# A change to a kernel

A Trainium2 kernel in raw Bass. Each change is traced through the code before it is run; then its result is given, and at the end why.

## The inputs

From the reference program:

~~~python
D_MODEL = 2048
BATCH = 1
SEQ = 256
DEPTH = 1
HEAD_DIM = 128
D_MIX = D_MODEL
GLA_HEADS = D_MIX // 2 // HEAD_DIM
GLA_DK = HEAD_DIM // 2
GLA_DV = HEAD_DIM
GLA_RANK = 16
GLA_TAU = 16.0
GLA_CHUNK = 64
FOX_HEADS = D_MIX // 4 // HEAD_DIM
FOX_BLOCK = 128
MEM_HEADS = 4
MEM_TOKENS = 256
N_OUT_HEADS = GLA_HEADS + FOX_HEADS + MEM_HEADS
D_FF = 4 * D_MODEL
EPS = 1e-6
N_MEM = 256
NSA_HEADS = 16
NSA_GROUPS = 4
NSA_HPG = NSA_HEADS // NSA_GROUPS
HEAD_DIM_2 = 64
NSA_WIDTH = NSA_HEADS * HEAD_DIM_2
KV_WIDTH = NSA_GROUPS * HEAD_DIM_2
CMP_LEN = 32
CMP_STRIDE = 16
CMP_HID = 2 * HEAD_DIM_2
SEL_BLK = 64
SEL_TOPN = 16
WIN = 512
Q_BLK = 128
FORCE_SCORE = 1e4
POOL_WINDOWS = (2, 4, 8, 16)
POOL_GROUPS = 4
POOL_WIDTH = D_MODEL // 2
POOL_GW = POOL_WIDTH // POOL_GROUPS
REL_BUCKETS = 32
REL_MAX_DIST = 2048
X_HEADS = 4
X_HEAD_DIM = 128
X_WIDTH = X_HEADS * X_HEAD_DIM
D_FF_2 = -(-8 * D_MODEL // (3 * 256)) * 256
_drawn_inputs = setup_inputs
def setup_inputs(seed=0):
    out = dict(first_inputs(seed))
    for name, value in second_inputs(seed + 1).items():
        if name != "x":
            out[name + "_2"] = value
    return out
def setup_inputs(seed=0):
    import zlib
    import numpy as np
    out = dict(_drawn_inputs(seed))
    spreads = {}
    factors = {'fox_q_norm_g': 8.0,
     'fox_k_norm_g': 8.0,
     'mem_norm_g': 6.809,
     'mem_q_norm_g': 8.0,
     'mem_k_norm_g': 8.0,
     'out_norm_g': 4.692,
     'mlp_norm_g': 2.924,
     'ln_ffn_post_2': 12.813,
     'cmp_pe_2': 16.68,
     'rel_bias_2': 7.553,
     'ln_mix_pre_2': 8.0,
     'ln_mix_post_2': 8.0,
     'ln_x_pre_2': 8.0,
     'ln_x_post_2': 8.0,
     'ln_mem_2': 8.0,
     'ln_ffn_pre_2': 3.119,
     'pool_scale_2': 8.0}
    for name, (base, spread) in spreads.items():
        noise = np.random.default_rng([zlib.crc32(name.encode()), seed]).standard_normal(out[name].shape)
        drawn = base * np.exp(spread * noise) if base else spread * noise
        out[name] = __import__('jax').numpy.asarray(drawn.astype(out[name].dtype))
    for name, factor in factors.items():
        out[name] = (out[name] * factor).astype(out[name].dtype)
    return out
~~~

## The kernel

This version passes the check below. Parts that the changes do not touch are left out, as marked.

~~~python
from contextlib import ExitStack
import numpy as np
import concourse.bass as bass
from concourse import mybir
F32 = mybir.dt.float32
F32R = mybir.dt.float32r
U32 = mybir.dt.uint32
ACT = mybir.ActivationFunctionType
ALU = mybir.AluOpType
AX = mybir.AxisListType.X
P = 128
S = 256
SB = S // P
D = 2048
KB = D // P
NT = 512
CK = 4
SLOTS = 4
EPS = 1e-6
NEG = -1e30
GLA_H, GLA_DK, GLA_DV, GLA_RANK, GLA_TAU = 8, 64, 128, 16, 16.0
HD = 128
# ... lines 23 to 32 left out
D_FF = 4 * D
# ... lines 34 to 47 left out
G_ATTN, G_MEM, G_MLP, G_MIX, G_X, G_MEM2, G_FFN, G_OUT = (16 * n for n in range(8))
B_GLA, G_FQ, G_FK, G_MQ, G_MK, G_POOL = 0, 4, 5, 6, 7, 8
# ... lines 50 to 80 left out
def hybrid_blocks_kernel(nc, a, c_base, c_bands, c_hot, out):
    es = ExitStack()
    with es:
        place = [1152]
        def sb(name, shape, dt=F32, at=None):
            size = 4 * int(np.prod(shape[1:]))
            if at is None:
                at = place[0]
                place[0] += (size + 31) // 32 * 32
            t = nc.alloc_sbuf_tensor_at(name, shape, dt, offset=at)
            spots[name] = at
            return t
        spots = {}
        def sem(name):
            return es.enter_context(nc.semaphore(name))
# ... lines 96 to 101 left out
        mix = sb("mix", [P, SB, D])
        proj_at = place[0]
        proj1 = sb("proj1", [P, SB, IN1], at=proj_at)
        proj2 = sb("proj2", [P, SB, IN2])
        xkv = sb("xkv", [P, SB, 1024])
        base_at = place[0]
        base = sb("base", [P, C_ALL])
        mkv = sb("mkv", [P, SB, 1024])
        gains = sb("gains", [P, P])
        gain_t = sb("gain_t", [P, P])
        gains2 = sb("gains2", [16, P])
        gain2_t = sb("gain2_t", [P, 16])
        fbias = sb("fbias", [4, 1])
        small = sb("small", [P, 256])
        stage_t = sb("stage_t", [P, 2, NT])
        ybuf = sb("ybuf", [P, SB, D], at=proj_at)
# ... lines 118 to 128 left out
        pt = sb("pt", [P, 8, 2, P], at=wa + 16384)
# ... lines 130 to 132 left out
        gqe = sb("gqe", [P, 2, 4, 2, P], at=wb + 8192)
        gke = sb("gke", [P, 2, 4, S], at=wb + 16384)
        att10 = sb("att10", [P, 8, P], at=wb + 24576)
        fox_o = sb("fox_o", [P, SB, 512], at=wb + 28672)
        gl = sb("gl", [P, 4, S], at=proj_at + 49408)
        gbt = sb("gbt", [P, 4, S], at=proj_at + 53504)
        fct = sb("fct", [4, 4, S], at=proj_at + 57600)
        squares = sb("squares", [P, SB, 512], at=spots["mix"])
        gz = sb("gz", [P, 4, S], at=spots["mix"] + 4096)
        head_junk = sb("head_junk", [P, 16, HD], at=spots["mix"])
        gqt = sb("gqt", [P, 4, S], at=spots["mix"] + 8192)
        gkt = sb("gkt", [P, 4, S], at=spots["mix"] + 12288)
        gw2 = sb("gw2", [GLA_RANK, 512], at=spots["stage_t"])
        gat = sb("gat", [GLA_RANK, S], at=spots["stage_t"] + 2048)
        g_ones = sb("g_ones", [P, S], at=spots["stage_t"] + 3072)
# ... lines 148 to 151 left out
        cmp_o = sb("cmp_o", [P, 8, S], at=spots["mix"] + 8192)
# ... lines 153 to 155 left out
        toep = sb("toep", [16, 512], at=proj_at + 2688)
# ... lines 157 to 168 left out
        probt = sb("probt", [P, 2, 1536], at=wb + 12288)
        diag = sb("diag", [P, 2, 8, P], at=wb + 24576)
# ... lines 171 to 175 left out
        ps_a = es.enter_context(nc.psum_tensor("ps_a", [P, 4 * NT], F32))
        ps_b = es.enter_context(nc.psum_tensor("ps_b", [P, 4 * NT], F32))
# ... lines 178 to 185 left out
        hi_done, lo_done, pe_half, evicted = sem("hi_done"), sem("lo_done"), sem("pe_half"), sem("evicted")
        ld = {n: sem(f"ld_{n}") for n in ("ident", "gains", "gains2", "base", "gw2", "hot", "rel",
                                          "toep", "flip", "cmp", "gain")}
# ... lines 189 to 191 left out
        dve_order, act_order, pool_order = sem("dve_order"), sem("act_order"), sem("pool_order")
        post_sq, post_var, post_std, post_done = sem("post_sq"), sem("post_var"), sem("post_std"), sem("post_done")
        a_tps, a_tsb = sem("att_tps"), sem("att_tsb")
        a_log, a_max, a_exp, a_pps, a_psb, a_o, a_out = (
            sem(n) for n in ("att_logits", "att_max", "att_exp", "att_pps", "att_psb", "att_o", "att_out"))
        hn = {n: sem("headnorm_" + n) for n in ("var", "std", "rstd", "rows")}
        gla = {n: sem("gla_" + n) for n in ("gaps", "gat", "zps", "z", "ln", "b", "d", "e", "q", "k", "zero",
                                            "tps", "tsb", "s", "att", "att0", "o", "out")}
        fx = {n: sem("fox_" + n) for n in ("z", "ln", "c")}
        gate_done, o_sq, o_var, o_std, o_rows = sem("gate_done"), sem("o_squares"), sem("o_var"), sem("o_std"), sem("o_rows")
        u_row_done, u_tps, u_hi, u_lo, d_add = sem("u_row"), sem("u_tps"), sem("u_hi"), sem("u_lo"), sem("down_added")
        ns = {n: sem("nsa_" + n) for n in ("rel", "tp", "tpsb", "flip", "bias", "dup", "t1", "t1s", "tk", "xpe", "t2", "t2s",
                                           "hid", "gelu", "hidr", "kv", "kvs", "log", "sub", "exp", "p", "pps", "psb",
                                           "oc", "cmp", "gate", "yps", "ysb", "pool", "pooled", "pool_hi", "vdup")}
        nb = {n: sem("branch_" + n) for n in ("logits", "max", "exp", "diag", "pt", "pts", "pv", "y", "hi", "lo")}
        merge_gate, y1_done = sem("merge_gate"), sem("y1_done")
        silu_done = sem("silu_done")
        stored = sem("stored")
        seg = {}
# ... lines 211 to 213 left out
        for name, tiles, chunks in (("memkv", 2, 4), ("xkv", 2, 4), ("in1", T1, 4), ("tail1", 1, 1), ("wout", 4, 4),
                                    ("mlp", 16, 8), ("in2", T2, 4), ("tail2", 1, 1), ("special", 4, 1), ("br", 8, 2),
                                    ("mixo", 4, 4), ("xq", 1, 4), ("xo", 4, 1), ("ffn", 11, 12)):
# ... lines 217 to 251 left out
            def linear(name, first, last, kchunks=4):
                c0 = seg[name][0]
                for t in range(first, last):
                    for k in range(kchunks):
                        load(c0 + t * kchunks + k, rows(w1[name], k * CK * P, CK * P, t * NT))
# ... lines 257 to 350 left out
        s_psq, s_pvar, s_pstd, s_prstd = (small[:, 88 + 2 * n:90 + 2 * n] for n in range(4))
# ... lines 352 to 354 left out
        s_oco = small[:, 192:224]
# ... lines 356 to 361 stand in the diff
            c = r * S if b else 2 * S + r * P
# ... lines 363 to 366 left out
        def pair_bank(x):
            return ps_a if x % 2 else ps_b
# ... lines 369 to 371 left out
        QUADS = {}
        at = 0
# ... lines 374 to 381 left out
        def opening(groups, halves, group, half_):
            group(0)
            for j in range(groups):
                if j + 1 < groups:
                    group(j + 1)
                for k in range(2 * j, 2 * j + 2):
                    if k < halves:
                        half_(k)
# ... lines 390 to 392 left out
        def _(act):
            order = [0]
            def link(ins):
                order[0] += 1
                ins.then_inc(act_order, 1)
                act.wait_ge(act_order, order[0])
            def copy(o, i):
                return nc.scalar.copy(o, i)
# ... lines 401 to 421 left out
            def evict(t, q_end, dst, n):
                act.wait_ge(pe_half, q_end)
                act.wait_ge(n_rstd, n + 1)
                for b in range(SB):
                    ins = nc.scalar.activation(dst(b), bank(2 * (t % 2) + b), ACT.Copy, scale=s_rstd[:, b:b + 1])
                ins.then_inc(evicted, 1)
            def post_squares(t, q_end):
                act.wait_ge(pe_half, q_end)
                if post_tile[0]:
                    act.wait_ge(post_sq, post_tile[0])
                for b in range(SB):
                    ins = nc.scalar.activation(junk[:, b * NT:(b + 1) * NT], bank(2 * (t % 2) + b), ACT.Square,
                                               accum_out=s_pp[:, 4 * b + post_tile[0] % 4:4 * b + post_tile[0] % 4 + 1])
                ins.then_inc(post_sq, 1)
                post_tile[0] += 1
            post_tile = [0]
            def linear(name, first, last, out_of=None, kchunks=4, opened=0):
# ... lines 439 to 441 left out
                for k in range(first * n, last * n):
                    if k >= opened:
                        hi(q0 + k, 0, chunk=c0 + k // 2)
                    if out_of is not None:
                        if (k + 1) % n == 0:
                            pend.append((k + 3, k // n))
# ... lines 448 to 455 stand in the diff
                    hi(q0 + k, 0, chunk=c0 + k // 2)
# ... lines 457 to 463 left out
            def square_sums(n):
# ... lines 465 to 474 left out
                for b in range(SB):
                    ins = nc.scalar.activation(junk[:], src[:, b], ACT.Square, accum_out=s_sq[:, b:b + 1])
                    if b == 0:
                        link(ins)
# ... lines 479 to 484 stand in the diff
                def group(j):
                    if j == 0 and free is not None:
                        act.wait_ge(pe_half, free)
                    for k in range(2 * j, 2 * j + 2):
                        b, kb = quad_dst(quads, k)
                        act.wait_ge(t_y, t0 + k + 1)
                        copy(xhi[:, kb:kb + 4, b * P:(b + 1) * P],
                             stage_t[:, (t0 + k) % 2].rearrange("p (k n) -> p k n", n=P)).then_inc(t_hi, 1)
# ... lines 493 to 502 stand in the diff
                return seg[names[names.index(name) + 1]][1]
            def post_norm(n):
                act.wait_ge(post_var, n + 1)
                nc.scalar.activation(s_pstd, s_pvar, ACT.Sqrt).then_inc(post_std, 1)
            def load_post_gain(name):
# ... lines 508 to 518 stand in the diff
            act.dma_start(fbias[:], a["fox_f_b"].rearrange("(r c) -> r c", c=1)).then_inc(ld["gw2"], 16)
# ... lines 520 to 539 left out
            def attn_rows(n, ps, q_scale, k_scale):
                act.wait_ge(a_tps, n + 1)
                nc.scalar.activation(qt[:].rearrange("p x s -> p (x s)"), ps[:, 0:1024], ACT.Copy, scale=q_scale)
                nc.scalar.activation(kt[:].rearrange("p x s -> p (x s)"), ps[:, 1024:2048], ACT.Copy, scale=k_scale
                                     ).then_inc(a_tsb, 1)
# ... lines 545 to 553 left out
            def probs(n, ps):
                act.wait_ge(a_pps, n + 1)
                copy(pt[:, 0:4], ps[:, 0:1024].rearrange("p (x k n) -> p x k n", k=2, n=P)).then_inc(a_psb, 1)
# ... lines 557 to 567 left out
            for l in range(8):
                act.wait_ge(gla["d"], l + 1)
                w = LEVELS_ALL[l]
# ... lines 571 to 609 stand in the diff
            def up_rows(g, i=None):
                more = 0 if i is None else i
                q = q0 + 8 if g == 0 else q0 + 16 + 16 * (g - 1)
                act.wait_ge(pe_half, q + more * 16)
# ... lines 614 to 691 left out
            def branch_exps(x):
                for t in range(2):
# ... lines 694 to 699 left out
                    ins.then_inc(nb["exp"], 1)
            branch_exps(0)
# ... lines 702 to 727 stand in the diff
            c0, q0, _ = seg["ffn"]
# ... lines 729 to 767 left out
            post_norm(2)
# ... lines 769 to 777 stand in the diff
            pool.wait_ge(hn["rstd"], 1)
            for n, v in enumerate(normed):
                for b in range(SB):
                    rows_ = v[:, b].rearrange("p (h d) -> p h d", d=HD)
# ... lines 782 to 790 stand in the diff
# ... lines 791 to 795 left out
# ... lines 796 to 801 stand in the diff
# ... lines 802 to 805 left out
                first = [t.rearrange("p x (m t) -> p (x m) t", t=2 * w)[:, :, 0:w] for t in (gke[:, l % 2], gkt[:], ge[:, l % 2])]
                G.tensor_tensor(*first, ALU.mult).then_inc(gla["k"], 1)
        @block.vector
        def _(dve):
            order = [0]
            V = nc.vector
            def link(ins):
                order[0] += 1
                ins.then_inc(dve_order, 1)
                dve.wait_ge(dve_order, order[0])
# ... lines 816 to 827 left out
            def q_end(name):
                names = list(seg)
                return seg[names[names.index(name) + 1]][1]
            def linear(name, first, last, evict=None, kchunks=4, opened=0):
# ... lines 832 to 834 left out
                for k in range(first * n, last * n):
                    if k >= opened:
                        lo(q0 + k, chunk=c0 + k // 2)
                    if evict is not None:
                        if (k + 1) % n == 0:
                            pend.append((k + 3, k // n))
                        if pend and pend[0][0] <= k:
# ... lines 842 to 850 stand in the diff
                    for b in range(SB):
                        ins = V.tensor_scalar(proj[:, b, col], bank(2 * ((t0 + t) % 2) + b), s_rstd[:, b:b + 1], None, ALU.mult)
                    ins.then_inc(evicted, 1)
# ... lines 854 to 876 left out
            def tail(name, n, before, proj, c1):
# ... lines 878 to 886 left out
                ins.then_inc(evicted, 1)
            def row_scale(n):
                dve.wait_ge(n_sq, n + 1)
                V.tensor_scalar(s_var, s_sq, 1.0 / D, EPS, ALU.mult, ALU.add).then_inc(n_var, 1)
# ... lines 891 to 897 stand in the diff
                    for k in range(2 * j, 2 * j + 2):
                        b, kb = quad_dst(quads, k)
                        dve.wait_ge(t_ps, t0 + k + 1)
                        if t0 + k >= 2:
                            dve.wait_ge(t_lo, t0 + k - 1)
                        ps = bank(4 + (t0 + k + 2) % 4)
                        if gain is None:
                            ins = V.tensor_copy(stage_t[:, (t0 + k) % 2], ps)
                        else:
                            ins = V.tensor_tensor(stage_t[:, (t0 + k) % 2].rearrange("p (k n) -> p k n", n=P),
# ... lines 908 to 913 stand in the diff
# ... lines 914 to 916 left out
# ... lines 917 to 927 stand in the diff
                    dve.wait_ge(ld["gain"], 16 * (n + 1))
                    for b in range(SB):
                        ins = V.tensor_tensor(ybuf[:, b, t * NT:(t + 1) * NT], bank(2 * (tile % 2) + b),
# ... lines 931 to 947 stand in the diff
            V.tensor_scalar(gain2_t[:, G_FQ:G_FQ + 3:2], gain2_t[:, G_FQ:G_FQ + 3:2], HD ** -0.5, None, ALU.mult).then_inc(gain_sb, 1)
# ... lines 949 to 1035 left out
            dve.wait_ge(ld["base"], 16)
            link(V.tensor_scalar(s_diag, s_diag, GLA_DK ** -0.5, None, ALU.mult))
            for b in range(SB):
                ins = V.tensor_tensor(att[:].rearrange("p (x b t) n -> p x b t n", b=SB, t=2)[:, :, b],
# ... lines 1040 to 1051 stand in the diff
                for t in range(2):
# ... lines 1053 to 1084 left out
            def probs(n, ps):
                dve.wait_ge(a_pps, n + 1)
                V.tensor_copy(pt[:, 4:8], ps[:, 1024:2048].rearrange("p (x k n) -> p x k n", k=2, n=P)).then_inc(a_psb, 1)
                dve.wait_ge(a_exp, n + 1)
                link(V.reciprocal(s_co, s_sum))
# ... lines 1090 to 1094 left out
            for l in range(8):
# ... lines 1096 to 1104 left out
                if l == 6:
                    dve.wait_ge(a_o, 1)
                    dve.wait_ge(o_sq, 1)
                    V.tensor_copy(fox_o[:].rearrange("p b (h d) -> p h b d", d=HD),
                                  ps_a[:, 0:1024].rearrange("p (h b d) -> p h b d", b=SB, d=HD)).then_inc(a_out, 1)
            scores(7)
            maxima(1, ps_a, False)
# ... lines 1112 to 1128 stand in the diff
                    elif n < 12:
                        src, g = fox_o[:, b, (n - 8) * HD:(n - 7) * HD], FG + (n - 8) * HD
                    else:
                        src, g = ps_a[:, (2 * (n - 12) + b) * HD:(2 * (n - 12) + b + 1) * HD], MG + (n - 12) * HD
# ... lines 1133 to 1141 stand in the diff
                        ins = V.tensor_tensor(dst[:, b, t * NT:(t + 1) * NT], dst[:, b, t * NT:(t + 1) * NT],
                                              bank(2 * (tile % 2) + b), ALU.add)
                    ins.then_inc(sem_, 1)
                return evict
# ... lines 1146 to 1159 stand in the diff
                dve.wait_ge(u_hi, base_ + g + 1 + more)
# ... lines 1161 to 1163 left out
            def down_add(dst, t, q, i=None, per=16, first=False, n0=0, banks=2):
                dve.wait_ge(pe_half, q + (0 if i is None else i * per))
                if n0 or i is not None:
                    dve.wait_ge(d_add, n0 + (0 if i is None else i * 4))
                for b in range(SB):
                    ps = bank(banks + 2 * (t % 2) + b)
                    d = dst[:, b, t * NT:(t + 1) * NT]
                    ins = V.tensor_copy(d, ps) if first else V.tensor_tensor(d, d, ps, ALU.add)
                ins.then_inc(d_add, 1)
# ... lines 1173 to 1193 left out
            for k in range(16):
# ... lines 1195 to 1200 left out
                    up_lo(ng - 1)
# ... lines 1202 to 1210 stand in the diff
                for b in range(SB):
# ... lines 1212 to 1271 left out
            V.tensor_tensor(yt[:], ps_a[:, :].rearrange("p (x s) -> p x s", s=S),
                            gain2_t[:, G_POOL:G_POOL + 8].unsqueeze(2).to_broadcast([P, 8, S]), ALU.mult).then_inc(ns["pooled"], 1)
            dve.wait_ge(ns["pps"], 1)
            V.tensor_copy(pct[:].rearrange("p b x n -> p (b x n)"), bank(5)).then_inc(ns["psb"], 1)
            dve.wait_ge(ns["oc"], 1)
# ... lines 1277 to 1283 stand in the diff
                        for b in range(SB):
# ... lines 1285 to 1291 left out
            def weights(x):
# ... lines 1293 to 1295 left out
                for t in range(2):
                    gv = gates[:, :, 3 * (2 * x + t) + 1:3 * (2 * x + t) + 3].rearrange("p b r -> p r b")
                    co = s_bco[:, y + 4 * t:y + 4 * t + 4].rearrange("p (r b) -> p r b", r=2)
                    ins = V.tensor_tensor(co, co, gv, ALU.mult)
                link(ins)
# ... lines 1301 to 1312 stand in the diff
            branch_maxima(0)
# ... lines 1314 to 1319 left out
            V.tensor_tensor(xlo[:, 8:16], yt[:], xhi[:, 8:16].bitcast(F32), ALU.subtract).then_inc(nb["lo"], 1)
            dve.wait_ge(merge_gate, 2)
            def merge(t, tile):
# ... lines 1323 to 1331 left out
                if br == 1:
                    dve.wait_ge(evicted, tile + 1)
                    for b in range(SB):
# ... lines 1335 to 1345 stand in the diff
            dve.wait_ge(a_o, 3)
            for b in range(SB):
                ins = V.tensor_tensor(mix[:, b, 0:512].rearrange("p (h d) -> p h d", d=HD),
                                      ps_b[:, 0:1024].rearrange("p (h b d) -> p h b d", b=SB, d=HD)[:, :, b],
# ... lines 1350 to 1357 stand in the diff
            ng = D_FF2 // NT
# ... lines 1359 to 1414 left out
            times_gain(1)
# ... lines 1416 to 1422 stand in the diff
            def half(q, banks, kbs, first, last, cols=NT, i=None, halves=0, xh=None, xl=None):
# ... lines 1424 to 1441 left out
            def tile(name, t, kchunks=4, kb0=0, i=None, tiles=0, halves=0, tt=None):
                c0, q0, t0 = seg[name]
                g = t0 + t
                free(g, i, tiles)
                n = 2 * kchunks
                for k in range(n):
                    half(q0 + t * n + k, (2 * (g % 2), 2 * (g % 2) + 1), (kb0 + 2 * k, kb0 + 2 * k + 1), k == 0, k == n - 1,
                         i=i, halves=halves)
# ... lines 1450 to 1462 left out
                def group(j):
                    ready(j)
                    for k in range(2 * j, 2 * j + 2):
                        b, kb = quad_dst(quads, k)
                        if t0 + k >= 4:
                            pe.wait_ge(t_y, t0 + k - 3)
                        o = bank(4 + (t0 + k + 2) % 4)
                        for m in range(4):
                            ins = nc.tensor.transpose(o[:, m * P:(m + 1) * P], src[:, b, (kb + m) * P:(kb + m + 1) * P], ident)
                        ins.then_inc(t_ps, 1)
                def first_half(k):
                    g, per = (tile0 + k // 4, 4) if name == "br" else (tile0, halves)
# ... lines 1475 to 1492 left out
            tile("memkv", 1)
            enter("n1", "xkv", mem_rows[:, 1], loaded(1))
            tile("xkv", 1)
# ... lines 1496 to 1604 left out
            logits(ps_a, 1, False)
# ... lines 1606 to 1619 stand in the diff
                if n >= 4:
# ... lines 1621 to 1626 stand in the diff
            def up_tile(q, i=None, per=0, banks=(0, 1), between=None):
# ... lines 1628 to 1752 left out
            for x in range(8):
                if x < 7:
# ... lines 1755 to 1777 stand in the diff
            tile("br", 0, 2, 0)
            pe.wait_ge(nb["lo"], 9)
            for t in range(1, 8):
                tile("br", t, 2, 8 * (t % 2))
            enter("y1", "mixo", mix, lambda j: pe.wait_ge(y1_done, j + 1))
            for t in range(1, 4):
                tile("mixo", t)
# ... lines 1785 to 1792 left out
                tile("xo", t, 1)
# ... lines 1794 to 1846 left out
~~~

## The check

Each version is built for the chip and then run in the instruction-level simulator with its race detector on. The run must end, and the outputs must be finite and agree with the reference within bounds. A version can fail by a data race, a semaphore race, a deadlock, NaN or inf, wrong values, a read of memory that it has not written, or a refusal by the build. The simulator fills memory that was never written with NaN and refuses most reads of bytes that still belong to an earlier tile. The race detector takes semaphore waits and drains, with what follows from them, as order. Queue order serves between TensorE's matmuls and transposes, except in the row-tile case below; on another engine it does not order a compute instruction's write after an earlier compute instruction's read, whatever the distance. It also counts as data races, when nothing orders them, two engines on one PSUM bank and 32-partition quadrant, reads included; two matmuls from different row tiles of one tiling mode into one bank and quadrant; and two Pool instructions in which different Q7 cores both read or both write the same 16 partitions, the cores being counted from each operand's start partition. A wait on an engine's compute instruction covers its earlier compute instructions. Most reads of SBUF or PSUM bytes last written under another tensor's name are refused, padding included.

## Change 1, to the kernel above

~~~diff
--- before.py
+++ after.py
@@ -356,6 +356,9 @@
         s_oss, s_ostd, s_orstd = small[:, 96:128], small[:, 128:160], small[:, 160:192]
         s_cmax, s_csum, s_cinv = small[:, 96:128], small[:, 128:160], small[:, 160:192]
         s_bmax, s_bneg, s_bsum, s_bco = (small[:, 96 + 16 * n:112 + 16 * n] for n in range(4))
+        O_PARTS = (slice(0, 12), slice(12, 16))
+        def by_head(v):
+            return v.rearrange("p (b h) -> p b h", b=SB)
         def branch_row(x, t, r, b):
             return 8 * (x % 2) + 4 * t + 2 * r + b
         def branch_prob(x, t, r, b):
@@ -448,8 +451,10 @@
                         if pend and pend[0][0] <= k:
                             _, t = pend.pop(0)
                             out_of(t, t0 + t, q0 + (t + 1) * n)
-                for _, t in pend:
-                    out_of(t, t0 + t, q0 + (t + 1) * n)
+                def rest():
+                    for _, t in pend:
+                        out_of(t, t0 + t, q0 + (t + 1) * n)
+                return rest
             def looped(name, pairs):
                 c0, q0, _ = seg[name]
                 for k in range(8, 16):
@@ -479,6 +484,10 @@
                 ins.then_inc(n_sq, 1)
                 act.wait_ge(n_var, n + 1)
                 nc.scalar.activation(s_std, s_var, ACT.Sqrt).then_inc(n_std, 1)
+            def ahead_of(name):
+                c0, q0, _ = seg[name]
+                for k in range(2):
+                    hi(q0 + k, 0, chunk=c0)
             def enter(quads, name, free=None, halves=8, first=None):
                 c0, q0, _ = seg[name]
                 t0, n = QUADS[quads]
@@ -493,10 +502,13 @@
                 def ahead(k):
                     if k + 4 < halves:
                         hi(q0 + k + 4, 0, chunk=c0 + (k + 4) // 2)
-                for k in range(min(4, halves)):
-                    hi(q0 + k, 0, chunk=c0 + k // 2)
+                if halves > 2:
+                    for k in range(3):
+                        hi(q0 + k, 0, chunk=c0 + k // 2)
                 if first is not None:
                     first()
+                if halves > 2:
+                    hi(q0 + 3, 0, chunk=c0 + 1)
                 opening(n // 2, halves, group, ahead)
             def q_end(name):
                 names = list(seg)
@@ -508,11 +520,11 @@
                 act.dma_start(post_gain[:], a[name][0:1, :].to_broadcast([P, D])).then_inc(ld["gain"], 16)
             enter("n0", "memkv")
             square_sums(0)
-            linear("memkv", 0, 2, lambda t, tile, q: evict(tile, q, lambda b: mkv[:, b, t * NT:(t + 1) * NT], 0), opened=8)
-            enter("n1", "xkv", q_end("memkv"))
+            rest = linear("memkv", 0, 2, lambda t, tile, q: evict(tile, q, lambda b: mkv[:, b, t * NT:(t + 1) * NT], 0), opened=8)
+            enter("n1", "xkv", q_end("memkv"), first=rest)
             square_sums(1)
-            linear("xkv", 0, 2, lambda t, tile, q: evict(tile, q, lambda b: xkv[:, b, t * NT:(t + 1) * NT], 1), opened=8)
-            enter("n2", "in1", q_end("xkv"))
+            rest = linear("xkv", 0, 2, lambda t, tile, q: evict(tile, q, lambda b: xkv[:, b, t * NT:(t + 1) * NT], 1), opened=8)
+            enter("n2", "in1", q_end("xkv"), first=rest)
             square_sums(2)
             c0, q0, _ = seg["in1"]
             act.dma_start(gw2[:], a["gla_a_w2"]).then_inc(ld["gw2"], 16)
@@ -571,39 +583,41 @@
                 v = ge[:, l % 2].rearrange("p x (m t) -> p (x m) t", t=2 * w)
                 nc.scalar.activation(v[:, :, w:], v[:, :, w:], ACT.Exp, scale=1.0 / GLA_TAU)
                 nc.scalar.activation(v[:, :, 0:w], v[:, :, 0:w], ACT.Exp, scale=-1.0 / GLA_TAU).then_inc(gla["e"], 1)
-                if l == 3:
+                if l == 4:
                     exps(0, True)
                 if l == 5:
                     probs(0, ps_a)
                 if l == 6:
                     act.wait_ge(a_o, 1)
                     head_squares(4, lambda hh, b: ps_a[:, (2 * hh + b) * HD:(2 * hh + b + 1) * HD], 8)
-            attn_rows(1, ps_a, gain2_t[:, G_MQ:G_MQ + 1], gain2_t[:, G_MK:G_MK + 1])
             act.wait_ge(evicted, seg["wout"][2])
             nc.scalar.activation(proj1[:, :, GG:GG + 1024], proj1[:, :, GG:GG + 1024], ACT.Silu).then_inc(gate_done, 1)
             nc.scalar.activation(proj1[:, :, FG:FG + 512], proj1[:, :, FG:FG + 512], ACT.Sigmoid).then_inc(gate_done, 1)
             nc.scalar.activation(proj1[:, :, MG:MG + 512], proj1[:, :, MG:MG + 512], ACT.Sigmoid).then_inc(gate_done, 1)
+            attn_rows(1, ps_a, gain2_t[:, G_MQ:G_MQ + 1], gain2_t[:, G_MK:G_MK + 1])
             exps(1, False, ps_a)
+            probs(1, ps_a)
             act.wait_ge(gla["o"], 1)
             head_squares(8, lambda hh, b: ps_b[:, b * 1024 + hh * HD:b * 1024 + (hh + 1) * HD], 0)
-            probs(1, ps_a)
+            def head_std(n):
+                act.wait_ge(o_var, n + 1)
+                c = O_PARTS[n]
+                nc.scalar.activation(by_head(s_ostd)[:, :, c], by_head(s_oss)[:, :, c], ACT.Sqrt).then_inc(o_std, 1)
+            head_std(0)
             act.wait_ge(a_o, 2)
             head_squares(4, lambda hh, b: ps_a[:, (2 * hh + b) * HD:(2 * hh + b + 1) * HD], 12)
-            act.wait_ge(o_var, 1)
-            nc.scalar.activation(s_ostd, s_oss, ACT.Sqrt).then_inc(o_std, 1)
-            act.wait_ge(o_rows, 1)
+            head_std(1)
             enter("o", "wout")
             act.wait_ge(t_hi, sum(QUADS["o"]))
             act.dma_start(hot[:], c_hot).then_inc(ld["hot"], 16)
             act.dma_start(relt[0:32, :], a["rel_bias_2"].rearrange("h b -> b h"), allow_slow_non_contiguous=True).then_inc(ld["rel"], 16)
-            linear("wout", 0, 2, opened=8)
             act.wait_ge(ns["tpsb"], 1)
             act.dma_start(toep_dram, toep[:]).then_inc(ld["toep"], 16)
-            linear("wout", 2, 3)
-            act.wait_ge(ld["toep"], 16)
+            linear("wout", 1, 2)
             for hh in range(NSA_H):
+                act.wait_ge(ld["toep"], 16)
                 act.dma_start(flip[:, hh], bass.AP(toep_dram.tensor, hh * 512, [[1, P], [1, S]])).then_inc(ld["flip"], 16)
-            linear("wout", 3, 4)
+            linear("wout", 2, 4)
             enter("n3", "mlp", q_end("wout"))
             square_sums(3)
             c0, q0, _ = seg["mlp"]
@@ -702,26 +716,28 @@
             for x in range(8):
                 if x < 7:
                     branch_exps(x + 1)
-                act.wait_ge(nb["pt"], x + 1)
-                copy(probt[:, x % 2, 0:1024], pair_bank(x)[:, 0:1024]).then_inc(nb["pts"], 1)
+                for r in range(2):
+                    act.wait_ge(nb["pt"], 2 * x + r + 1)
+                    copy(probt[:, x % 2, r * 768:r * 768 + 512], pair_bank(x)[:, r * 512:(r + 1) * 512]).then_inc(nb["pts"], 1)
                 act.wait_ge(nb["y"], x + 1)
                 copy(xhi[:, x], stage_t[:, x % 2, 0:S]).then_inc(nb["hi"], 1)
             linear("br", 0, 2, kchunks=2)
             linear("br", 2, 8, kchunks=2)
             enter("y1", "mixo", q_end("br"))
             load_post_gain("ln_mix_post_2")
-            linear("mixo", 0, 4, lambda t, tile, q: post_squares(tile, q), opened=8)
-            enter("n5", "xq", q_end("mixo"), first=lambda: post_norm(0))
+            rest = linear("mixo", 0, 4, lambda t, tile, q: post_squares(tile, q), opened=8)
+            enter("n5", "xq", q_end("mixo"), first=lambda: (rest(), post_norm(0)))
             act.wait_ge(post_done, 8)
             load_post_gain("ln_x_post_2")
             square_sums(5)
             evict(seg["xq"][2], q_end("xq"), lambda b: qx[:, b], 5)
+            ahead_of("xo")
             attn_rows(2, ps_b, HD ** -0.5, 1.0)
             exps(2, False, ps_b)
             probs(2, ps_b)
             enter("xo", "xo", q_end("xq"), halves=2)
-            linear("xo", 0, 4, lambda t, tile, q: post_squares(tile, q), kchunks=1, opened=2)
-            enter("n6", "ffn", q_end("xo"), first=lambda: post_norm(1))
+            rest_xo = linear("xo", 0, 4, lambda t, tile, q: post_squares(tile, q), kchunks=1, opened=2)
+            enter("n6", "ffn", q_end("xo"), first=lambda: (rest_xo(), post_norm(1)))
             square_sums(6)
             act.wait_ge(post_done, 16)
             load_post_gain("ln_ffn_post_2")
@@ -769,9 +785,12 @@
         @block.gpsimd
         def _(pool):
             for n, (rows_, src) in enumerate(((mem_rows[:, 0], "mem"), (mem_rows[:, 1], "mem_2"), (h, "x"))):
+                if n:
+                    pool.wait_ge(pe_half, 6 * n - 5)
                 for j in range(4):
                     c = slice(j * NT, (j + 1) * NT)
                     pool.dma_start(rows_[:, :, c], a[src][0].rearrange("(b p) d -> p b d", p=P)[:, :, c]).then_inc(norm_loaded[n][j], 16)
+            pool.wait_ge(pe_half, 16)
             pool.dma_start(base[:, P:], c_base[:, P:]).then_inc(ld["base"], 16)
             G = nc.gpsimd
             normed = (mkv[:, :, 0:512], proj1[:, :, FQ:FQ + 512], proj1[:, :, FK:FK + 512], proj1[:, :, MQ:MQ + 512])
@@ -782,9 +801,6 @@
                     ins = G.tensor_tensor(rows_, rows_, s_hrstd[:, 8 * n + 4 * b:8 * n + 4 * b + 4].unsqueeze(2).to_broadcast([P, 4, HD]), ALU.mult)
             ins.then_inc(hn["rows"], 1)
             pool.wait_ge(pe_half, seg["wout"][1])
-            G.memset(gke[:], 0.0)
-            G.memset(gqe[:], 0.0).then_inc(gla["zero"], 1)
-            pool.wait_ge(gla["zero"], 1)
             def distance(l):
                 w = LEVELS_ALL[l]
                 if l >= 2:
@@ -796,6 +812,8 @@
                 G.tensor_tensor(ge[:, l % 2].rearrange("p x (m t) -> p (x m) t", t=2 * w), v,
                                 v[:, :, w - 1:w].to_broadcast([P, 4 * S // (2 * w), 2 * w]), ALU.subtract).then_inc(gla["d"], 1)
             distance(0)
+            G.memset(gke[:], 0.0).then_inc(gla["zero"], 1)
+            pool.wait_ge(gla["zero"], 1)
             for l in range(8):
                 w = LEVELS_ALL[l]
                 if l < 7:
@@ -842,9 +860,11 @@
                             _, t = pend.pop(0)
                             dve.wait_ge(pe_half, q0 + (t + 1) * n)
                             evict(t, t0 + t)
-                for _, t in pend:
-                    dve.wait_ge(pe_half, q0 + (t + 1) * n)
-                    evict(t, t0 + t)
+                def rest():
+                    for _, t in pend:
+                        dve.wait_ge(pe_half, q0 + (t + 1) * n)
+                        evict(t, t0 + t)
+                return rest
             def looped(name, pairs, odd, proj):
                 c0, q0, t0 = seg[name]
                 def out_of(t, col):
@@ -891,7 +911,11 @@
                 dve.wait_ge(n_std, n + 1)
                 V.reciprocal(s_rstd, s_std).then_inc(n_rstd, 1)
                 dve.wait_ge(n_rstd, n + 1)
-            def enter(quads, name, gain=None, halves=8, first=None):
+            def ahead_of(name):
+                c0, q0, _ = seg[name]
+                for k in range(2):
+                    lo(q0 + k, chunk=c0)
+            def enter(quads, name, gain=None, halves=8, first=None, rows_of=None, late=False):
                 c0, q0, _ = seg[name]
                 t0, n = QUADS[quads]
                 def group(j):
@@ -908,6 +932,8 @@
                                                   ps.rearrange("p (k n) -> p k n", n=P),
                                                   gain[:, kb:kb + 4].unsqueeze(2).to_broadcast([P, 4, P]), ALU.mult)
                         ins.then_inc(t_y, 1)
+                    if rows_of is not None and j + 2 < n // 2:
+                        rows_of(j + 2)
                     for k in range(2 * j, 2 * j + 2):
                         b, kb = quad_dst(quads, k)
                         dve.wait_ge(t_hi, t0 + k + 1)
@@ -917,11 +943,19 @@
                 def ahead(k):
                     if k + 4 < halves:
                         lo(q0 + k + 4, chunk=c0 + (k + 4) // 2)
-                for k in range(min(4, halves)):
-                    lo(q0 + k, chunk=c0 + k // 2)
+                def begin(j):
+                    group(j)
+                    if late and j == 0:
+                        for k in range(4):
+                            lo(q0 + k, chunk=c0 + k // 2)
+                if halves > 2 and not late:
+                    for k in range(3):
+                        lo(q0 + k, chunk=c0 + k // 2)
                 if first is not None:
                     first()
-                opening(n // 2, halves, group, ahead)
+                if halves > 2 and not late:
+                    lo(q0 + 3, chunk=c0 + 1)
+                opening(n // 2, halves, begin, ahead)
             def post_gained(n):
                 def evict(t, tile):
                     dve.wait_ge(post_sq, 4 * n + t + 1)
@@ -931,17 +965,19 @@
                                               post_gain[:, t * NT:(t + 1) * NT], ALU.mult)
                     ins.then_inc(evicted, 1)
                 return evict
-            def post_norm(n, by_rows=False):
+            def post_rows(pairs):
+                for t, b in pairs:
+                    c = slice(t * NT, (t + 1) * NT)
+                    V.scalar_tensor_tensor(h[:, b, c], ybuf[:, b, c], s_prstd[:, b:b + 1], h[:, b, c], ALU.mult,
+                                           ALU.add).then_inc(post_done, 1)
+            def post_group(j):
+                post_rows([(j, b) for b in range(SB)])
+            def post_norm(n):
                 dve.wait_ge(post_sq, 4 * (n + 1))
                 link(V.reduce_sum(s_psq, s_pp.rearrange("p (b t) -> p b t", t=4), axis=AX))
                 V.tensor_scalar(s_pvar, s_psq, 1.0 / D, EPS, ALU.mult, ALU.add).then_inc(post_var, 1)
                 dve.wait_ge(post_std, n + 1)
                 link(V.reciprocal(s_prstd, s_pstd))
-                for t, b in ([(t, b) for b in range(SB) for t in range(4)] if by_rows else
-                             [(t, b) for t in range(4) for b in range(SB)]):
-                    c = slice(t * NT, (t + 1) * NT)
-                    V.scalar_tensor_tensor(h[:, b, c], ybuf[:, b, c], s_prstd[:, b:b + 1], h[:, b, c], ALU.mult,
-                                           ALU.add).then_inc(post_done, 1)
             dve.wait_ge(gain_ps, 2)
             link(V.tensor_copy(gain_t[:], bank(7)[:, 0:P]))
             link(V.tensor_copy(gain2_t[:], bank(7)[:, P:P + 16]))
@@ -1040,12 +1076,10 @@
                                       ident.unsqueeze(1).unsqueeze(1).to_broadcast([P, 4, 2, P]),
                                       s_diag[:, 8 * b:8 * b + 8].rearrange("p (x t) -> p x t", t=2).unsqueeze(3).to_broadcast([P, 4, 2, P]),
                                       ALU.mult)
-            ins.then_inc(gla["att0"], 1)
+            V.memset(gqe[:], 0.0).then_inc(gla["att0"], 1)
             dve.wait_ge(gla["att0"], 1)
             def decayed_q(l):
                 dve.wait_ge(gla["e"], l + 1)
-                if l == 0:
-                    dve.wait_ge(gla["zero"], 1)
                 if l >= 2:
                     dve.wait_ge(gla["s"], l - 1)
                 w = LEVELS_ALL[l]
@@ -1112,17 +1146,16 @@
             dve.wait_ge(a_pps, 2)
             V.tensor_copy(pt[:, 4:8], ps_a[:, 1024:2048].rearrange("p (x k n) -> p x k n", k=2, n=P)).then_inc(a_psb, 1)
             link(head_weights(1))
-            dve.wait_ge(o_sq, 3)
-            link(V.tensor_tensor(s_oss, s_oss, s_oco, ALU.mult))
-            link(V.tensor_tensor(s_oss, s_oss, s_oco, ALU.mult))
-            V.tensor_scalar(s_oss, s_oss, 1.0 / HD, EPS, ALU.mult, ALU.add).then_inc(o_var, 1)
-            dve.wait_ge(o_std, 1)
-            link(V.reciprocal(s_orstd, s_ostd))
-            link(V.tensor_tensor(s_orstd, s_orstd, s_oco, ALU.mult))
-            dve.wait_ge(gate_done, 3)
-            dve.wait_ge(gla["o"], 1)
-            dve.wait_ge(a_o, 2)
-            for n in range(16):
+            def head_rstd(n):
+                dve.wait_ge(o_sq, 2 + n)
+                ss, std, rstd, co = (by_head(v)[:, :, O_PARTS[n]] for v in (s_oss, s_ostd, s_orstd, s_oco))
+                link(V.tensor_tensor(ss, ss, co, ALU.mult))
+                link(V.tensor_tensor(ss, ss, co, ALU.mult))
+                V.tensor_scalar(ss, ss, 1.0 / HD, EPS, ALU.mult, ALU.add).then_inc(o_var, 1)
+                dve.wait_ge(o_std, n + 1)
+                link(V.reciprocal(rstd, std))
+                link(V.tensor_tensor(rstd, rstd, co, ALU.mult))
+            def head_out(n):
                 for b in range(SB):
                     if n < 8:
                         src, g = ps_b[:, b * 1024 + n * HD:b * 1024 + (n + 1) * HD], GG + n * HD
@@ -1133,9 +1166,19 @@
                     y = 16 * b + n
                     ins = V.scalar_tensor_tensor(mix[:, b, n * HD:(n + 1) * HD], src, s_orstd[:, y:y + 1], proj1[:, b, g:g + HD],
                                                  ALU.mult, ALU.mult)
-            ins.then_inc(o_rows, 1)
-            dve.wait_ge(o_rows, 1)
-            enter("o", "wout", gain_t[:, G_OUT:G_OUT + 16])
+                if n % 4 == 3:
+                    ins.then_inc(o_rows, 1)
+            dve.wait_ge(gla["o"], 1)
+            dve.wait_ge(gate_done, 3)
+            head_rstd(0)
+            for n in range(12):
+                head_out(n)
+            dve.wait_ge(a_o, 2)
+            head_rstd(1)
+            for n in range(12, 16):
+                head_out(n)
+            dve.wait_ge(o_rows, 4)
+            enter("o", "wout", gain_t[:, G_OUT:G_OUT + 16], late=True)
             def add_to(dst, sem_):
                 def evict(t, tile):
                     for b in range(SB):
@@ -1146,14 +1189,14 @@
             dve.wait_ge(t_ps, sum(QUADS["o"]))
             dve.wait_ge(ld["rel"], 16)
             V.memset(relt[32:33, :], 1.0).then_inc(ns["rel"], 1)
-            linear("wout", 0, 2, add_to(h, evicted), opened=8)
             dve.wait_ge(ns["tp"], 1)
             V.tensor_copy(toep[:], bank(4)[0:16, :]).then_inc(ns["tpsb"], 1)
-            linear("wout", 2, 4, add_to(h, evicted))
+            linear("wout", 0, 3, add_to(h, evicted), opened=8)()
             for n in range(8):
                 dve.wait_ge(ns["flip"], n + 1)
                 V.tensor_copy(bias[:, 2 * n:2 * n + 2].rearrange("p h k -> p (h k)"), bank(4 + n % 4)).then_inc(ns["bias"], 1)
-            enter("n3", "mlp", gain_t[:, G_MLP:G_MLP + 16])
+            rest_wout = linear("wout", 3, 4, add_to(h, evicted))
+            enter("n3", "mlp", gain_t[:, G_MLP:G_MLP + 16], first=rest_wout)
             row_scale(3)
             def up_lo(g, i=None, base_=0):
                 more = 0 if i is None else i
@@ -1202,9 +1245,11 @@
                 if k in (12, 14):
                     t = k // 2 - 6
                     down_add(h, t, q0 + k0 + 10 + 2 * t, n0=4 * (ng - 1) + t - 3)
-            for t in (2, 3):
-                down_add(h, t, q0 + k0 + 10 + 2 * t, n0=4 * (ng - 1) + t - 3)
-            enter("n4", "in2", gain_t[:, G_MIX:G_MIX + 16])
+            def last_downs():
+                for t in (2, 3):
+                    down_add(h, t, q0_mlp + k0_mlp + 10 + 2 * t, n0=4 * (D_FF // NT - 1) + t - 3)
+            q0_mlp, k0_mlp = q0, k0
+            enter("n4", "in2", gain_t[:, G_MIX:G_MIX + 16], first=last_downs)
             row_scale(4)
             before = looped("in2", T2 // 2, True, proj2)
             for r in range(2):
@@ -1277,7 +1322,7 @@
             V.tensor_copy(cmp_o[:].rearrange("p x s -> p (x s)"), ps_a[:, :]).then_inc(ns["cmp"], 1)
             def branch_maxima(x):
                 if x >= 2:
-                    dve.wait_ge(nb["pt"], x - 1)
+                    dve.wait_ge(nb["pt"], 2 * (x - 1))
                 for t in range(2):
                     dve.wait_ge(nb["logits"], 2 * x + t + 1)
                     for r in range(2):
@@ -1301,12 +1346,14 @@
                 V.tensor_tensor(diag[:, x % 2], ident.unsqueeze(1).to_broadcast([P, 8, P]),
                                 s_bco[:, y:y + 8].unsqueeze(2).to_broadcast([P, 8, P]), ALU.mult).then_inc(nb["diag"], 1)
             def outputs(x):
-                dve.wait_ge(nb["pt"], x + 1)
-                V.tensor_copy(probt[:, x % 2, 1024:1536], pair_bank(x)[:, 1024:1536]).then_inc(nb["pts"], 1)
+                for r in range(2):
+                    dve.wait_ge(nb["pt"], 2 * x + r + 1)
+                    V.tensor_copy(probt[:, x % 2, r * 768 + 512:(r + 1) * 768], pair_bank(x)[:, 1024 + r * 512:1280 + r * 512]
+                                  ).then_inc(nb["pts"], 1)
                 dve.wait_ge(nb["pv"], x + 1)
                 for t in range(2):
                     r = slice(t * HD2, (t + 1) * HD2)
-                    ins = V.tensor_tensor(stage_t[r, x % 2, 0:S], pair_bank(x)[r, 1536 + t * S:1536 + (t + 1) * S], cmp_o[r, x], ALU.add)
+                    ins = V.tensor_tensor(stage_t[r, x % 2, 0:S], pair_bank(x)[r, t * S:(t + 1) * S], cmp_o[r, x], ALU.add)
                 ins.then_inc(nb["y"], 1)
                 dve.wait_ge(nb["hi"], x + 1)
                 V.tensor_tensor(xlo[:, x], stage_t[:, x % 2, 0:S], xhi[:, x].bitcast(F32), ALU.subtract).then_inc(nb["lo"], 1)
@@ -1335,11 +1382,17 @@
                         dst = mix[:, b, n * NT:(n + 1) * NT]
                         ins = V.tensor_tensor(dst, dst, proj2[:, b, NM + D + n * NT:NM + D + (n + 1) * NT], ALU.add)
                     ins.then_inc(y1_done, 1)
-            linear("br", 0, 8, merge, kchunks=2)
-            enter("y1", "mixo")
-            linear("mixo", 0, 4, post_gained(0), opened=8)
-            enter("n5", "xq", gain_t[:, G_X:G_X + 16], first=lambda: post_norm(0))
+            rest_br = linear("br", 0, 8, merge, kchunks=2)
+            enter("y1", "mixo", first=rest_br)
+            rest = linear("mixo", 0, 4, post_gained(0), opened=8)
+            def residual(n, rest):
+                rest()
+                post_norm(n)
+                post_group(0)
+                post_group(1)
+            enter("n5", "xq", gain_t[:, G_X:G_X + 16], first=lambda: residual(0, rest), rows_of=post_group)
             row_scale(5)
+            ahead_of("xo")
             dve.wait_ge(pe_half, q_end("xq"))
             maxima(2, ps_b, False)
             probs(2, ps_b)
@@ -1350,8 +1403,8 @@
                                       s_co.rearrange("p (h b) -> p h b", b=SB)[:, :, b].unsqueeze(2).to_broadcast([P, 4, HD]), ALU.mult)
             ins.then_inc(a_out, 1)
             enter("xo", "xo", halves=2)
-            linear("xo", 0, 4, post_gained(1), kchunks=1, opened=2)
-            enter("n6", "ffn", gain_t[:, G_FFN:G_FFN + 16], first=lambda: post_norm(1))
+            rest_xo = linear("xo", 0, 4, post_gained(1), kchunks=1, opened=2)
+            enter("n6", "ffn", gain_t[:, G_FFN:G_FFN + 16], first=lambda: residual(1, rest_xo), rows_of=post_group)
             row_scale(6)
             c0, q0, _ = seg["ffn"]
             gbase, sbase, dbase = D_FF // NT, 2 * (D_FF // NT), 4 * (D_FF // NT)
@@ -1416,7 +1469,8 @@
             down_add(ybuf, 3, q0 + k0 + 16, n0=dbase + 4 * (ng - 1), banks=4)
             times_gain(2)
             link(times_gain(3))
-            post_norm(2, by_rows=True)
+            post_norm(2)
+            post_rows([(t, b) for b in range(SB) for t in range(4)])
         @block.tensor
         def _(pe):
             mm = nc.tensor.matmul
@@ -1606,14 +1660,13 @@
             gla_out()
             turn(ps_a, 1, False)
             weigh(ps_a, 1, lambda hh, k: mkv[:, k, 512 + hh * HD:512 + (hh + 1) * HD], False)
-            enter("o", "wout", mix, lambda j: pe.wait_ge(o_rows, 1))
-            tile("wout", 1)
+            enter("o", "wout", mix, lambda j: pe.wait_ge(o_rows, 4))
             pe.wait_ge(ld["hot"], 16)
             pe.wait_ge(ns["rel"], 1)
             pe.wait_ge(t_y, sum(QUADS["o"]))
             mm(bank(4)[0:16, :], relt[0:33, :], hot[0:33, 0:512], start=True, stop=True).then_inc(ns["tp"], 1)
+            tile("wout", 1)
             tile("wout", 2)
-            tile("wout", 3)
             pe.wait_ge(ns["tpsb"], 1)
             pe.wait_ge(ld["flip"], 16 * NSA_H)
             for n in range(8):
@@ -1621,6 +1674,7 @@
                     pe.wait_ge(ns["bias"], n - 3)
                 mm(bank(4 + n % 4), hot[:, 512:512 + P], flip[:, 2 * n:2 * n + 2].rearrange("p h k -> p (h k)"),
                    start=True, stop=True).then_inc(ns["flip"], 1)
+            tile("wout", 3)
             pe.wait_ge(ns["bias"], 8)
             enter("n3", "mlp", h, lambda j: pe.wait_ge(evicted, seg["wout"][2] + j + 1))
             c0, q0, _ = seg["mlp"]
@@ -1755,23 +1809,23 @@
                     branch_qk(x + 1)
                 ps = pair_bank(x)
                 pe.wait_ge(nb["diag"], x + 1)
-                for t in range(2):
-                    for r in range(2):
+                for r in range(2):
+                    for t in range(2):
                         for b in range(SB):
                             for k in range(b + 1):
-                                c = (r * 2 + t) * S + b * P if k == 0 else 1024 + (r * 2 + t) * P
+                                c = r * 512 + t * S + b * P if k == 0 else 1024 + r * 512 + t * P
                                 ins = mm(ps[:, c:c + P], branch_prob(x, t, r, b)[:, k * P:(k + 1) * P],
                                          diag[:, x % 2, 4 * t + 2 * r + b], start=True, stop=True)
-                ins.then_inc(nb["pt"], 1)
-                pe.wait_ge(nb["pts"], 2 * (x + 1))
+                    ins.then_inc(nb["pt"], 1)
                 if x == 0:
                     pe.wait_ge(ns["vdup"], 1)
-                o = ps[:, 1536:2048]
+                o = ps[:, 0:512]
                 for r in range(2):
+                    pe.wait_ge(nb["pts"], 4 * x + 2 * (r + 1))
                     v0, v1 = (vdup[:, k, r, x // 2].rearrange("p x d -> p (x d)") for k in range(2))
-                    mm(o, v0, probt[:, x % 2, r * 512:(r + 1) * 512], start=r == 0, stop=False)
+                    mm(o, v0, probt[:, x % 2, r * 768:r * 768 + 512], start=r == 0, stop=False)
                     ins = mm(o.rearrange("p (t s) -> p t s", t=2)[:, :, P:S], v1,
-                             probt[:, x % 2, 1024 + r * S:1024 + (r + 1) * S].rearrange("p (t s) -> p t s", t=2),
+                             probt[:, x % 2, r * 768 + 512:(r + 1) * 768].rearrange("p (t s) -> p t s", t=2),
                              start=False, stop=r == 1)
                 ins.then_inc(nb["pv"], 1)
             pe.wait_ge(nb["lo"], 8)
~~~

### Trace

1. Hunks in order.
- Helpers `O_PARTS`, `by_head`: column views of `small`.
- ACT and DVE `linear` return `rest`, so the last evictions are deferred. `ahead_of` and the reordered `enter` move the early `hi`/`lo` halves.
- memkv, xkv, mixo, xo, br and wout callers pass `rest` as `first`.
- ACT GLA loop: `exps(0, True)` moves from l=3 to l=4, `attn_rows(1)` goes after the gates, and `head_std` splits the square root in two. The `o_rows` wait is gone from ACT.
- Pool: `pe_half` waits before loads. The gke memset moves after `distance(0)`, and the gqe memset moves to DVE.
- DVE: head output split 12+4, `o_rows` now counts 4, late `lo`, and residual rows by group.
- wout, toep and flip are reordered on PE, ACT and DVE.
- Branch loop: `nb["pt"]` twice per x, `nb["pts"]` four times per x, probt laid out in 768-column parts, PV output moved from bank 3 to bank 0 of the pair.

2. Is any `rest` dropped? The printed callers with an evictor are memkv, xkv, mixo and xo on ACT, and wout (0,3), wout (3,4), br, mixo and xo on DVE. Each result is called directly or through `first`. Calls such as `linear("wout", 1, 2)` on ACT have no evictor.

3. Can deferral deadlock? In xo n=2: tile 0 is evicted at k=4, tile 1 at k=6, and tiles 2 and 3 stay pending. The next `enter` does `lo(q0+0..2)`. With a depth of four halves (the `ahead` distance), these need xo halves 4, 5 and 6. Half 4 needs the banks of tile 0 and half 6 those of tile 1, both evicted. In br only tile 7 is pending, and it holds back no br half. Progress holds.

4. memkv evictor and `s_rstd`: ACT runs `rest` inside `enter("n1")`, before `square_sums(1)`. DVE rewrites `s_rstd` only after `dve.wait_ge(n_sq, n + 1)`, which covers the ACT reads.

5. Pool loads: n=1 waits for `pe_half` 1, n=2 for 7, base for 16. memkv has 2*8=16 halves and uses only mem_rows[:,0], so all three counts are reachable.

6. The gqe memset now follows the att product on DVE and carries `gla["att0"]`, which DVE waits for before `decayed_q`. The gke memset is followed by `pool.wait_ge(gla["zero"], 1)`. Both zero fills precede their writers. What DVE last read at wb+8192 is left out.

7. Head counts: `o_sq` reaches 1 at l=6, 2 after the eight GLA heads, 3 after the last four. `head_rstd(0)` waits for 2 and `head_rstd(1)` for 3. Columns 0:12 and 12:16 are disjoint. `o_rows` rises at n=3, 7, 11, 15, giving 4, which DVE and PE await. ps_b is read by DVE while ACT reads ps_a, so the banks differ.

8. What of the ACT scratch? `head_junk` is [P,16,HD] at `spots["mix"]`, 8192 bytes, exactly mix[:,0,:]. Formerly DVE wrote mix only after `o_sq` 3. Now `head_out(0..11)` writes after `o_sq` 2, while `head_squares(4, ..., 12)` may still write its scratch. If a call numbers its slots from 0 by head and row, it touches slots 0..7, the bytes of heads 0..7 at b=0: a race. If slots go by head, they are 12..15 and harmless. The body of `head_squares` is left out, so this stays possible only.

9. wout order: PE needs `ns["rel"]` before tile 1. DVE sets it right after `enter("o")` and ACT loads relt and hot after its own `enter`. DVE then copies toep before `linear("wout", 0, 3)`, and PE issues `tp` before tile 1. ACT waits for `tpsb`, then converts tile 1. The flips come after tile 2 on PE and after the called rest on DVE, then tile 3. No cycle appears. The toep bytes lie in proj1, whose gate reads ended before `o_rows` 4.

10. `ahead_of("xo")` writes two weight halves before `attn_rows(2)`. Whether qt or kt share those bytes depends on left-out placements, so no finding rests on it.

11. Residual groups: `post_group(0)` and `post_group(1)` run in `first`, then `rows_of(2)` in group 0 and `rows_of(3)` in group 1. That makes 8 increments of `post_done`, matching `act.wait_ge(post_done, 8)`.

12. Branch layout. For r=0 PE writes columns 0:512 (bank 0) and 1024:1280 (bank 2). For r=1 it writes 512:1024 (bank 1) and 1536:1792 (bank 3). ACT copies `r*512:(r+1)*512` to probt r*768, and DVE copies `1024 + r*512:1280 + r*512` to r*768+512. The PV operands use the same offsets, so the values agree. While PE fills banks 1 and 3, readers use 0 and 2. `branch_maxima` waits for `2 * (x - 1)`, both parts of x-2.

13. The count on `nb["pts"]`. ACT increments it for r=0 and r=1, and so does DVE. PE issues both probability parts, with `nb["pt"]` at 2x+1 and 2x+2, before it waits at all. Then:
`pe.wait_ge(nb["pts"], 4 * x + 2 * (r + 1))`.
At x=0, r=0 the threshold is 2. The intended pair is ACT r=0 plus DVE r=0. Can another pair meet it? ACT needs only `nb["pt"]` 1 and 2, both available, so ACT r=0 plus ACT r=1 makes 2 with DVE having copied nothing. DVE r=0 plus DVE r=1 also makes 2. No line makes either engine's r=1 copy wait for the other's r=0 copy. At x=3 the base is 12 and the threshold 14: the same three pairs. At x=7 it is 30: the same. The r=1 threshold, 4x+4, is the full total and is sound. The old `2 * (x + 1)` was also a full total with one increment per engine.

14. Consequence: after a wrong pair, the matmul with v1 reads probt 512:768 that DVE may not have written. After the DVE pair, `o = ps[:, 0:512]` starts in bank 0 while ACT may still read it. The Trainium skill's PSUM page says two engines on one bank and quadrant at once collide. The wait itself is ambiguous before either access.

15. Does `branch_qk(x+1)` guard bank 0 against the y read of x-1? Its waits are left out. Logits appear to span all four banks, so a `y` wait is probable but unseen.

16. Weighing: the r=0 wait on `nb["pts"]` can be met by different increments at every x, from printed lines alone. A data race on probt and bank 0 follows from it. The mix/head_junk overlap would come earlier, but rests on an unseen index. The forecast is a semaphore race at the branch PV wait, with a data race as the next most likely report.

Verdict before the run: it fails with a semaphore race (chance of passing: 6 in 100).

### Result

The version failed with a data race.

~~~text
RaceCondition: Single-core race (core 0)
WRITE(mix_55) without proper synchronization with prior op WRITE(head_junk_91) which is Activation instruction #260, but this WRITE is only synchronized with Activation instructions through #259.
Prior Instruction I-1307 : ACT Activation wait:S[o_squares]>=2 out=[dt.float32@head_junk_91_set:[[2048, 128], [1, 128]], dt.float32@small_66_set+108:[[256, 128], [1, 1]]] in=[dt.float32@ps_a_set:[[2048, 128], [1, 128]], 0, 1, 0] func=ActivationFunctionType.Square 
Current Instruction I-3507 : DVE TensorScalarPtr wait:S[dve_order]>=22 out=[dt.float32@mix_55_set:[[4096, 128], [1, 128]]] in=[dt.float32@ps_b_set:[[2048, 128], [1, 128]], dt.float32@small_66_set+160:[[256, 128], [1, 1]], dt.float32@proj1_56_set+2048:[[12328, 128], [1, 128]]] op0=AluOpType.mult reverse0=False op1=AluOpType.mult reverse1=False apply_transpose=False is_tensor_scalar_addr=False is_scalar_tensor_tensor=True is_tensor_tensor_scan=False negate_second_output=False 
~~~

## Trying a fix

Step 8 found this: ACT #260 writes `head_junk` slot 0 and small+108, head 12's sum at b=0, while DVE knows only `o_squares` 2, through #259. Heads 12 to 15 need scratch outside columns 0:1536. Step 13's ambiguous `nb["pts"]` count also needs one semaphore per engine.

~~~diff
--- before.py
+++ after.py
@@ -204,5 +204,5 @@
                                            "hid", "gelu", "hidr", "kv", "kvs", "log", "sub", "exp", "p", "pps", "psb",
                                            "oc", "cmp", "gate", "yps", "ysb", "pool", "pooled", "pool_hi", "vdup")}
-        nb = {n: sem("branch_" + n) for n in ("logits", "max", "exp", "diag", "pt", "pts", "pv", "y", "hi", "lo")}
+        nb = {n: sem("branch_" + n) for n in ("logits", "max", "exp", "diag", "pt", "pts", "pts_dve", "pv", "y", "hi", "lo")}
         merge_gate, y1_done = sem("merge_gate"), sem("y1_done")
         silu_done = sem("silu_done")
@@ -606,5 +606,11 @@
             head_std(0)
             act.wait_ge(a_o, 2)
-            head_squares(4, lambda hh, b: ps_a[:, (2 * hh + b) * HD:(2 * hh + b + 1) * HD], 12)
+            act.wait_ge(o_sq, 2)
+            for hh in range(4):
+                for b in range(SB):
+                    y = 16 * b + 12 + hh
+                    ins = nc.scalar.activation(mix[:, b, (12 + hh) * HD:(13 + hh) * HD], ps_a[:, (2 * hh + b) * HD:(2 * hh + b + 1) * HD],
+                                               ACT.Square, accum_out=s_oss[:, y:y + 1])
+            ins.then_inc(o_sq, 1)
             head_std(1)
             enter("o", "wout")
@@ -1350,5 +1356,5 @@
                     dve.wait_ge(nb["pt"], 2 * x + r + 1)
                     V.tensor_copy(probt[:, x % 2, r * 768 + 512:(r + 1) * 768], pair_bank(x)[:, 1024 + r * 512:1280 + r * 512]
-                                  ).then_inc(nb["pts"], 1)
+                                  ).then_inc(nb["pts_dve"], 1)
                 dve.wait_ge(nb["pv"], x + 1)
                 for t in range(2):
@@ -1822,5 +1828,6 @@
                 o = ps[:, 0:512]
                 for r in range(2):
-                    pe.wait_ge(nb["pts"], 4 * x + 2 * (r + 1))
+                    pe.wait_ge(nb["pts"], 2 * x + r + 1)
+                    pe.wait_ge(nb["pts_dve"], 2 * x + r + 1)
                     v0, v1 = (vdup[:, k, r, x // 2].rearrange("p x d -> p (x d)") for k in range(2))
                     mm(o, v0, probt[:, x % 2, r * 768:r * 768 + 512], start=r == 0, stop=False)
~~~

Squares of heads 12 to 15 now land in those heads' own columns of `mix`, which DVE writes only after `o_sq` 3. At b=1 they cover old `gkt` bytes, whose readers likely finish before `gla["o"]`. Each `pts` semaphore now has one producer, so 2x+r+1 names one copy. One more semaphore is used. An unprinted `pts` wait, or the unseen placements behind `ahead_of("xo")` and the early `hi` halves, could still fail. Chance of passing: 72 in 100.

The patched version passed the check.

The pass confirms the two cures together on the simulator; the patched version was not run on a chip, and no run tested the `pts` split alone. The patch cures the fault and gives up no part of the change. Waiting for `o_sq` 3 before `head_out(0)` would also mend it, but would lose the early head rows. One correction: #259 is reached through `dve.wait_ge(o_std, n + 1)`; it is the square root in `head_std(0)`. That `gkt` readers had finished was a guess, since their waits are left out. The branch wait did not need one semaphore per engine: one per part, each awaited at its full count, would serve as well.

## Why change 1 failed

Except between TensorE's matmuls and transposes, a write needs synchronization with the earlier write to the same bytes: the rule behind the message. Before change 1, `dve.wait_ge(o_sq, 3)` held every head output behind all the squares.

The branch wait breaks another rule: an increment that a wait did not count races when it can meet the wait in place of a counted one and is ordered neither after the wait nor after the increments counted. One engine's r=1 copy is ordered neither after the r=0 wait nor after the other engine's r=0 copy, which that wait means to count.

A chip is exposed too, since the Trainium skill's overview calls unsynchronized concurrent access to one memory a real hazard. Whether the output is corrupted there was not tested.

The trace in hindsight. Step 16 went wrong. Step 8 had named the exact pair, but step 16 set it aside because it "rests on an unseen index" and ranked the `nb["pts"]` wait first.

It left the two slot numberings equally plausible. The printed sizes favour one. `head_junk` has 16 slots, and the eight-head call makes 8 * 2 = 16 squares, one slot each when numbered from 0. Numbering by head alone would put the b=0 and b=1 squares in one slot. The index line is not printed, so this was a strong inference, and the message's element 0 bears it out. The removed wait and the shared address were printed.

Step 7 checked the counts, the columns of the sums and the PSUM banks. Step 8 supplied the missing SBUF check.

The fault in step 13 follows from the printed lines, though no run reported it. In the patched version `pts` counts ACT's copies and `pts_dve` counts DVE's, each awaited at `2 * x + r + 1`.

To carry over. When one wait for all parts is split so that output starts after the first part, check whether bytes that the later parts still read or write, their scratch included, are placed over that output. If the scratch index is hidden, compare its slot count with the number of writes per call before calling the overlap unlikely.
